# A change to a kernel

A Trainium2 kernel in Tile for eight cores. Each change is traced through the code before it is run; then its result is given, and at the end why.

## The reference

~~~python
import math
import jax, jax.numpy as jnp
from jax import lax
import numpy as np
D_MODEL = 1024
BATCH = 1
SEQ = 1024
DEPTH = 2
N_A = max(1, DEPTH // 2)
N_B = DEPTH - N_A
D_RNN = 1280
RNN_BLOCKS = 10
RNN_BW = D_RNN // RNN_BLOCKS
CONV_WIDTH = 4
LRU_C = 8.0
N_HEADS = 8
QK_NOPE = 128
QK_ROPE = 64
V_DIM = 128
KV_RANK = 256
Q_RANK = 384
ROPE_THETA = 10000.0
Q_BLOCK = 128
ATTN_SCALE = (QK_NOPE + QK_ROPE) ** -0.5
EPS = 1e-6
kernel_name = "yoco_rglru_mla_hybrid"
def rms_norm(x, g):
    xf = x.astype(jnp.float32)
    y = xf * lax.rsqrt(jnp.mean(xf * xf, axis=-1, keepdims=True) + EPS)
    return (y * g.astype(jnp.float32)).astype(x.dtype)
def rope_tables(seq_len):
    pos = jnp.arange(seq_len, dtype=jnp.float32)
    inv = ROPE_THETA ** (-jnp.arange(0, QK_ROPE, 2, dtype=jnp.float32) / QK_ROPE)
    ang = pos[:, None] * inv[None, :]
    return jnp.cos(ang), jnp.sin(ang)
def apply_rope(x, cos, sin):
    xf = x.astype(jnp.float32)
    x1, x2 = jnp.split(xf, 2, axis=-1)
    out = jnp.concatenate([x1 * cos - x2 * sin, x2 * cos + x1 * sin], axis=-1)
    return out.astype(x.dtype)
def causal_depthwise_conv(x, w, b):
    c = x.shape[-1]
    y = lax.conv_general_dilated(
        x, w[:, None, :].astype(x.dtype), window_strides=(1,),
        padding=[(CONV_WIDTH - 1, 0)], dimension_numbers=("NWC", "WIO", "NWC"),
        feature_group_count=c)
    return y + b
def _lin_combine(left, right):
    a1, b1 = left
    a2, b2 = right
    return a1 * a2, a2 * b1 + b2
def rglru_layer(x, norm_g, w_in, conv_w, conv_b, w_rg, b_rg, w_ig, b_ig, lam, w_out):
    bsz, seq, _ = x.shape
    h = rms_norm(x, norm_g)
    u = h @ w_in
    xb, gate = u[..., :D_RNN], u[..., D_RNN:]
    xb = causal_depthwise_conv(xb, conv_w, conv_b)
    xblk = xb.reshape(bsz, seq, RNN_BLOCKS, RNN_BW)
    r = jax.nn.sigmoid(jnp.einsum("bsnc,ncd->bsnd", xblk, w_rg).reshape(bsz, seq, D_RNN) + b_rg)
    i = jax.nn.sigmoid(jnp.einsum("bsnc,ncd->bsnd", xblk, w_ig).reshape(bsz, seq, D_RNN) + b_ig)
    log_a = -LRU_C * r.astype(jnp.float32) * jax.nn.softplus(-lam.astype(jnp.float32))
    a = jnp.exp(log_a)
    bterm = jnp.sqrt(-jnp.expm1(2.0 * log_a)) * (i * xb).astype(jnp.float32)
    _, hs = lax.associative_scan(_lin_combine, (a, bterm), axis=1)
    y = hs.astype(x.dtype) * jax.nn.silu(gate)
    return y @ w_out
def mla_shared_kv(x_stream, norm_kv, w_dkv, kv_norm, w_uk, w_uv, cos, sin):
    h = rms_norm(x_stream, norm_kv)
    ckr = h @ w_dkv
    c_kv = rms_norm(ckr[..., :KV_RANK], kv_norm)
    k_rope = apply_rope(ckr[..., KV_RANK:], cos[None], sin[None])
    k_nope = jnp.einsum("bsc,chd->bshd", c_kv, w_uk)
    v = jnp.einsum("bsc,chd->bshd", c_kv, w_uv)
    return k_nope, k_rope, v
def causal_block_attention(q_nope, q_rope, k_nope, k_rope, v):
    bsz, seq, nh, _ = q_nope.shape
    nb = seq // Q_BLOCK
    qn = q_nope.reshape(bsz, nb, Q_BLOCK, nh, QK_NOPE).transpose(1, 0, 2, 3, 4)
    qr = q_rope.reshape(bsz, nb, Q_BLOCK, nh, QK_ROPE).transpose(1, 0, 2, 3, 4)
    kpos = jnp.arange(seq)
    def one_block(args):
        qn_b, qr_b, bi = args
        s = jnp.einsum("bqhd,bkhd->bhqk", qn_b, k_nope, preferred_element_type=jnp.float32)
        s = s + jnp.einsum("bqhr,bkr->bhqk", qr_b, k_rope, preferred_element_type=jnp.float32)
        s = s * ATTN_SCALE
        qpos = bi * Q_BLOCK + jnp.arange(Q_BLOCK)
        mask = kpos[None, :] <= qpos[:, None]
        s = jnp.where(mask[None, None], s, -jnp.inf)
        p = jax.nn.softmax(s, axis=-1)
        return jnp.einsum("bhqk,bkhd->bqhd", p.astype(v.dtype), v)
    o = lax.map(one_block, (qn, qr, jnp.arange(nb)))
    return o.transpose(1, 0, 2, 3, 4).reshape(bsz, seq, nh, V_DIM)
def mla_layer(x, norm_g, w_in, q_norm, w_uq, w_out, k_nope, k_rope, v, cos, sin):
    bsz, seq, _ = x.shape
    h = rms_norm(x, norm_g)
    u = h @ w_in
    c_q = rms_norm(u[..., :Q_RANK], q_norm)
    gate = u[..., Q_RANK:]
    q = jnp.einsum("bsc,chd->bshd", c_q, w_uq)
    q_nope = q[..., :QK_NOPE]
    q_rope = apply_rope(q[..., QK_NOPE:], cos[None, :, None], sin[None, :, None])
    o = causal_block_attention(q_nope, q_rope, k_nope, k_rope, v)
    y = o.reshape(bsz, seq, N_HEADS * V_DIM) * jax.nn.silu(gate)
    return y @ w_out
def setup_float32(seed: int = 0) -> dict:
    key = jax.random.key(0)
    ks = jax.random.split(key, 24)
    f32 = jnp.float32
    nrm = lambda k, shape, fan_in: jax.random.normal(k, shape, f32) * (fan_in ** -0.5)
    gain = lambda k, shape: 1.0 + 0.02 * jax.random.normal(k, shape, f32)
    small = lambda k, shape: 0.01 * jax.random.normal(k, shape, f32)
    u = jax.random.uniform(ks[8], (N_A, D_RNN), f32, 0.9, 0.999)
    a0 = u ** (1.0 / LRU_C)
    lam = jnp.log(a0) - jnp.log1p(-a0)
    return {
        "x": jax.random.normal(ks[0], (BATCH, SEQ, D_MODEL), f32),
        "norm_a": gain(ks[1], (N_A, D_MODEL)),
        "w_in_a": nrm(ks[2], (N_A, D_MODEL, 2 * D_RNN), D_MODEL),
        "conv_w": nrm(ks[3], (N_A, CONV_WIDTH, D_RNN), CONV_WIDTH),
        "conv_b": small(ks[4], (N_A, D_RNN)),
        "w_rg": nrm(ks[5], (N_A, RNN_BLOCKS, RNN_BW, RNN_BW), RNN_BW),
        "b_rg": small(ks[6], (N_A, D_RNN)),
        "w_ig": nrm(ks[7], (N_A, RNN_BLOCKS, RNN_BW, RNN_BW), RNN_BW),
        "b_ig": small(ks[9], (N_A, D_RNN)),
        "lru_lambda": lam,
        "w_out_a": nrm(ks[10], (N_A, D_RNN, D_MODEL), D_RNN),
        "norm_kv": gain(ks[11], (D_MODEL,)),
        "w_dkv": nrm(ks[12], (D_MODEL, KV_RANK + QK_ROPE), D_MODEL),
        "kv_norm": gain(ks[13], (KV_RANK,)),
        "w_uk": nrm(ks[14], (KV_RANK, N_HEADS, QK_NOPE), KV_RANK),
        "w_uv": nrm(ks[15], (KV_RANK, N_HEADS, V_DIM), KV_RANK),
        "norm_b": gain(ks[16], (N_B, D_MODEL)),
        "w_in_b": nrm(ks[17], (N_B, D_MODEL, Q_RANK + N_HEADS * V_DIM), D_MODEL),
        "q_norm": gain(ks[18], (N_B, Q_RANK)),
        "w_uq": nrm(ks[19], (N_B, Q_RANK, N_HEADS, QK_NOPE + QK_ROPE), Q_RANK),
        "w_out_b": nrm(ks[20], (N_B, N_HEADS * V_DIM, D_MODEL), N_HEADS * V_DIM),
        "final_norm": gain(ks[21], (D_MODEL,)),
    }
def reference_float32(x, norm_a, w_in_a, conv_w, conv_b, w_rg, b_rg, w_ig, b_ig, lru_lambda, w_out_a,
              norm_kv, w_dkv, kv_norm, w_uk, w_uv,
              norm_b, w_in_b, q_norm, w_uq, w_out_b, final_norm):
    seq = x.shape[1]
    cos, sin = rope_tables(seq)
    k_nope = k_rope = v = None
    for layer in range(DEPTH):
        if layer < N_A:
            x = x + rglru_layer(x, norm_a[layer], w_in_a[layer], conv_w[layer], conv_b[layer],
                                w_rg[layer], b_rg[layer], w_ig[layer], b_ig[layer],
                                lru_lambda[layer], w_out_a[layer])
        else:
            if layer == N_A:
                k_nope, k_rope, v = mla_shared_kv(x, norm_kv, w_dkv, kv_norm, w_uk, w_uv, cos, sin)
            j = layer - N_A
            x = x + mla_layer(x, norm_b[j], w_in_b[j], q_norm[j], w_uq[j], w_out_b[j],
                              k_nope, k_rope, v, cos, sin)
    return rms_norm(x, final_norm)
_drawn_inputs = setup_float32
def setup_float32(seed=0):
    import zlib
    import numpy as np
    out = dict(_drawn_inputs(seed))
    spreads = {}
    factors = {'norm_a': 5.453,
     'b_rg': 8.0,
     'b_ig': 8.0,
     'norm_kv': 8.0,
     'kv_norm': 8.0,
     'norm_b': 8.0,
     'q_norm': 8.0,
     'final_norm': 2.748}
    for name, (base, spread) in spreads.items():
        noise = np.random.default_rng([zlib.crc32(name.encode()), seed]).standard_normal(out[name].shape)
        drawn = base * np.exp(spread * noise) if base else spread * noise
        out[name] = __import__('jax').numpy.asarray(drawn.astype(out[name].dtype))
    for name, factor in factors.items():
        out[name] = (out[name] * factor).astype(out[name].dtype)
    return out
def setup_inputs():
    return {k: jnp.asarray(v).astype(jnp.bfloat16) for k, v in setup_float32(0).items()}
def reference(**inputs):
    out = reference_float32(**{k: v.astype(jnp.float32) for k, v in inputs.items()})
    return jax.tree.map(lambda v: v.astype(jnp.bfloat16), out)
~~~

## The kernel

This version passes the check below. Parts that the changes do not touch are left out, as marked.

~~~python
import numpy as np
from concourse import mybir, bass
import concourse.tile as tile
from concourse import replica_groups as rg
ACT = mybir.ActivationFunctionType
OP = mybir.AluOpType
AX = mybir.AxisListType
BF = mybir.dt.bfloat16
F32 = mybir.dt.float32
F16 = mybir.dt.float16
G8 = [list(range(8))]
ALL = ("core_a", "core_b", "hbm")
S = 1024
D = 1024
R = 1280
EPS = 1e-6
SCALE = (128 + 64) ** -0.5
# ... lines 18 to 48 left out
def _peer(arm, rank):
    base = arm.logical - arm.logical % 8
    phys = rg.logical_to_physical_core_id(base + rank, 0)
    ca = rg.CoreAddress.from_physical(phys)
    return ca.pnc, ca.rid, rg.get_dma_mask_from_physical(arm.pa.phys, phys)
def _engines(mask):
    return bin(mask).count("1")
def kernel(tc, ins, outs):
# ... lines 57 to 61 left out
    V, A, P, T, SY = nc.vector, nc.scalar, nc.gpsimd, nc.tensor, nc.sync
    E = mybir.EngineType
    with tc.sbuf_pool(name="sb", bufs=1) as sb:
        la_cm = tc.sbuf_pool(name="la", bufs=1)
        la = la_cm.__enter__()
        pa_cm = tc.psum_pool(name="pa", bufs=8)
        pp = pa_cm.__enter__()
        def bank(name, shape=(128, 512), dt=F32):
            return pp.tile(list(shape), dt, name=name, tag="bank")
        pid = SY.partition_id()
        vpid = V.partition_id()
        ppid = P.partition_id()
        pown0 = (ppid % 2) * 128
        own0 = (vpid % 2) * 128
        oth0 = 128 - own0
        xo = la.tile([128, 2, D], BF, name="xo")
        for a in range(2):
            SY.dma_start(out=xo[:, a, :], in_=ins["x"][0, bass.ds((pid // 2) * 256 + 128 * a, 128), :])
        xh = la.tile([3, D], BF, name="xh")
        SY.dma_start(out=xh[:], in_=ins["x"][0, bass.ds((((pid // 2) + 3) % 4) * 256 + 253, 3), :])
        pct = sb.tile([128, 137], F32, name="pct")
        SY.dma_start(out=pct[:], in_=pc_d[bass.ds(pid, 1), :, :].rearrange("a p f -> (a p) f"))
        lamr = la.tile([5, 128], BF, name="lamr")
        A.dma_start(out=lamr[:], in_=ins["lru_lambda"][0].rearrange("(t p) -> t p", p=128))
        ident = sb.tile([128, 128], F16, name="ident")
        A.dma_start(out=ident[:], in_=id_d[:, :])
# ... lines 88 to 93 left out
        rows = {}
# ... lines 95 to 122 left out
        SY.dma_start(out=wrg[:], in_=ins["w_rg"][0].rearrange("n c d -> c n d"))
        SY.dma_start(out=wig[:], in_=ins["w_ig"][0].rearrange("n c d -> c n d"))
        load_win(640, 1280, 1280)
        woa = sb.tile([128, 5, D], BF, name="woa")
        SY.dma_start(out=woa[:], in_=ins["w_out_a"][0].rearrange("(k p) n -> p k n", p=128))
        wdkv = la.tile([128, 8, 320], BF, name="wdkv")
        SY.dma_start(out=wdkv[:], in_=ins["w_dkv"][:, :].rearrange("(k p) n -> p k n", p=128))
        wib = sb.tile([128, 8, 1408], BF, name="wib")
        SY.dma_start(out=wib[:, :, 0:384], in_=ins["w_in_b"][0, :, 0:384].rearrange("(k p) n -> p k n", p=128))
        wuk = sb.tile([128, 2, 128], BF, name="wuk")
        SY.dma_start(out=wuk[:], in_=ins["w_uk"][:, 0, :].rearrange("(k p) n -> p k n", p=128))
        wuv = sb.tile([128, 2, 128], BF, name="wuv")
        SY.dma_start(out=wuv[:], in_=ins["w_uv"][:, 0, :].rearrange("(k p) n -> p k n", p=128))
        wuq = sb.tile([128, 3, 256], BF, name="wuq")
        uq = ins["w_uq"][0, :, 0, :].rearrange("(k p) n -> p k n", p=128)
        SY.dma_start(out=wuq[:, :, 0:192], in_=uq)
        SY.dma_start(out=wuq[:, :, 192:224], in_=uq[:, :, 160:192])
        SY.dma_start(out=wuq[:, :, 224:256], in_=uq[:, :, 128:160])
        def load_wib(c0, c1):
            SY.dma_start(out=wib[:, :, c0:c1], in_=ins["w_in_b"][0, :, c0:c1].rearrange("(k p) n -> p k n", p=128))
        load_wib(384, 640)
        identb = sb.tile([128, 128], BF, name="identb")
        mhalf = sb.tile([128, 2], F32, name="mhalf")
        V.memset(mhalf[:], -0.5)
        def powm(out, ms, eps=EPS):
            n, p = out.shape[1], out.shape[0]
            if eps:
                P.tensor_scalar(ms, ms, eps, None, op0=OP.add)
            P.tensor_tensor(out, ms, mhalf[0:p, 0:n], op=OP.pow)
        ms_cm = tc.manual_schedule(engines={E.Activation, E.PE, E.DVE, E.Pool, E.SP})
# ... lines 153 to 159 stand in the diff
        def spin(n, w=512):
            pw0 = bank("pw0")
            for k in range(n):
                T.matmul(pw0[:, 0:w], lhsT=ones[:, 0:128], rhs=ones[:, 0:w], start=True, stop=True)
        spin(5)
        plam = bank("plam", (128, 8), BF)
# ... lines 166 to 185 stand in the diff
            a, b = rows[nm]
            return prm[:, a:b]
        spin(5)
        ppar = bank("ppar", (128, 64), BF)
        T.transpose(ppar[:], par[:], identb[0:64, 0:64])
        spin(2)
# ... lines 192 to 205 stand in the diff
        for t in (0, 4):
# ... lines 207 to 231 stand in the diff
        tl = la.tile([128, NT, TW], F32, name="tl")
        sv = la.tile([128, NT, TW], F16, name="sv")
        ix = la.tile([128, NT, TW], F16, name="ix")
        qx = la.tile([128, NT, TW], F16, name="qx")
        pf = la.tile([128, NT, TW], F16, name="pf")
        bt = la.tile([128, NT, TW], F16, name="bt")
        hs = la.tile([128, NT, TW], F16, name="hs")
# ... lines 239 to 263 stand in the diff
                T.matmul(pc[:, 0:TW], lhsT=diag[:, t, j, :], rhs=xb[:, t, j:j + TW], start=(j == 0), stop=(j == 3))
            V.tensor_scalar(xc[:, t, :], pc[:, 0:TW], prms("cb")[:, t:t + 1], None, op0=OP.add)
        def decay(t):
            V.scalar_tensor_tensor(qx[:, t, :], av[:, t, :], 1.0, ix[:, t, :], op0=OP.add, op1=OP.mult)
            V.tensor_tensor_scan(pf[:, t, :], av[:, t, :], zero[:], 1.0, op0=OP.mult, op1=OP.add)
        def mm_gates(t):
            pr = bank("pr")
            T.matmul(pr[:, 0:TW], lhsT=wrg[:, t, :], rhs=xc[:, t, :], start=True, stop=True)
            pi = bank("pi")
# ... lines 273 to 280 stand in the diff
        def mm_gate(t):
            pg = bank("pg")
            for k in range(8):
                T.matmul(pg[:, 0:TW], lhsT=win[:, k, 640 + 128 * t:768 + 128 * t], rhs=hT[:, k, 3:259], start=(k == 0), stop=(k == 7))
            pgs[t] = pg
        mm_xb(0)
# ... lines 287 to 303 stand in the diff
        decay(3)
        for t in range(NT):
            mm_gate(t)
        ppar2 = bank("ppar2", (128, 32), BF)
        T.transpose(ppar2[:], par2[:], identb[0:32, 0:32])
        decay(NT - 1)
        for t in range(NT):
            A.activation(sv[:, t, :], tl[:, t, :], ACT.Sqrt, scale=0.25)
        for t in range(NT):
            A.activation(sg[:, t, :], pgs[t][:, 0:TW], ACT.Silu)
# ... lines 314 to 322 stand in the diff
            inp(P, t)
        for t in range(NT):
            if t in (0, 2):
                inp(V, t)
            V.tensor_tensor_scan(hs[:, t, :], av[:, t, :], bt[:, t, :], 0.0, op0=OP.mult, op1=OP.add)
        V.tensor_copy(csrc[:, 5:10].unsqueeze(2), hs[:, :, TW - 1:TW])
        xres = sb.tile([128, D], BF, name="xres")
        with tc.collective(replica_groups=G8, shared_outs=[cg[:]], sems=1, alternate_barrier_sems=True) as cc:
            inc = cc.remote_dma_broadcast_einops(cg[:], csrc[:], remote_sem=cc.sems[0], repeat="R p f -> S p R f")
            P.tensor_copy(xres[:], xo[:, bass.ds(ppid % 2, 1), :].rearrange("p a f -> p (a f)"))
            cc.wait_inc(cc.sems[0], inc, acquire=[cg[:]])
# ... lines 334 to 343 stand in the diff
            A.activation(wdkvn[:, k, :], wdkv[:, k, :], ACT.Copy, scale=prms("nkv")[:, k:k + 1])
        pw = bank("pw")
# ... lines 346 to 360 stand in the diff
        cs = la.tile([128, NT, 5], F32, name="cs")
        V.tensor_tensor_scan(cs[:].rearrange("p t c -> p (t c)"), ca[:].rearrange("p t c -> p (t c)"),
                             ch[:].rearrange("p t c -> p (t c)"), 0.0, op0=OP.mult, op1=OP.add)
# ... lines 364 to 416 stand in the diff
        V.tensor_scalar(rtab[:], pct[:, 0:128], rs1[:], None, op0=OP.mult)
        pkv = bank("pkv")
        for k in range(8):
            T.matmul(pkv[:, 0:320], lhsT=hT2[k // 4][:, k % 4, :], rhs=wdkvn[:, k, :], start=(k == 0), stop=(k == 7))
        pq = bank("pq")
        for k in range(8):
            T.matmul(pq[:, 0:384], lhsT=hT2[k // 4][:, k % 4, :], rhs=wibn[:, k, :], start=(k == 0), stop=(k == 7))
        la_cm.__exit__(None, None, None)
        at_cm = tc.sbuf_pool(name="at", bufs=1, reuse_waits="tile")
        at = at_cm.__enter__()
        msl = at.tile([128, 2], F32, name="msl")
        rsl = at.tile([128, 2], F32, name="rsl")
        ckr = at.tile([128, 384], F16, name="ckr")
# ... lines 430 to 434 left out
        def latent(ps, n, j):
            A.activation(sq[:, 0:n], ps[:, 0:n], ACT.Square, scale=n ** -0.5, accum_out=msl[:, j:j + 1])
            V.scalar_tensor_tensor(msl[:, j:j + 1], msx[:], EPS, msl[:, j:j + 1], op0=OP.mult, op1=OP.add)
            powm(rsl[:, j:j + 1], msl[:, j:j + 1], 0.0)
        def send_t(src, dst):
            pt = bank("pt3", (128, 3, 128), F16)
# ... lines 441 to 445 left out
        def gate_mm(i0, i1):
            for i in range(i0, i1):
                hh, k = divmod(i, 8)
# ... lines 449 to 453 left out
        gq = at.tile([128, 3, 8, 128], F16, name="gq")
        with tc.collective(replica_groups=G8, shared_outs=[gkv[:], gq[:]], sems=2, alternate_barrier_sems=True) as cc:
            latent(pkv, 256, 0)
            for k in range(4):
                A.activation(hb[:, k, :], hT2[0][:, k, :], ACT.Copy, scale=prms("nb")[:, k:k + 1])
            V.tensor_tensor(kt1[:], pkv[:, 256:320], rtab[:, 0:64], op=OP.mult)
            V.tensor_tensor(kt2[:, 0:32], pkv[:, 288:320], rtab[:, 64:96], op=OP.mult)
            V.tensor_tensor(kt2[:, 32:64], pkv[:, 256:288], rtab[:, 96:128], op=OP.mult)
            V.tensor_tensor(ckr[:, 256:320], kt1[:], kt2[:], op=OP.add)
            V.tensor_tensor(ckr[:, 320:384], kt1[:], kt2[:], op=OP.add)
            gate_mm(0, 1)
            V.tensor_scalar(ckr[:, 0:256], pkv[:, 0:256], rsl[:, 0:1], None, op0=OP.mult)
            latent(pq, 384, 1)
            for k in range(4, 8):
                A.activation(hb[:, k, :], hT2[1][:, k - 4, :], ACT.Copy, scale=prms("nb")[:, k:k + 1])
            send_t(ckr, skv)
            gate_mm(1, 6)
            V.tensor_scalar(cq[:], pq[:, 0:384], rsl[:, 1:2], None, op0=OP.mult)
            send_t(cq, scq)
            i1 = cc.remote_dma_broadcast_einops(gkv[:], skv[:], remote_sem=cc.sems[0], repeat="R p t f -> S p t R f")
# ... lines 474 to 482 stand in the diff
        wob = at.tile([128, 8, D], BF, name="wob")
        SY.dma_start(out=wob[:], in_=ins["w_out_b"][0].rearrange("(k p) n -> p k n", p=128))
        fn = at.tile([128, D], BF, name="fn")
        SY.dma_start(out=fn[:], in_=ins["final_norm"][:].unsqueeze(0).to_broadcast([128, D]))
        wukn = at.tile([128, 2, 128], F16, name="wukn")
        wuvn = at.tile([128, 2, 128], F16, name="wuvn")
        wuqn = at.tile([128, 3, 256], F16, name="wuqn")
        for k in range(2):
            V.tensor_scalar(wukn[:, k, :], wuk[:, k, :], prms("kvn")[:, k:k + 1], None, op0=OP.mult)
            V.tensor_scalar(wuvn[:, k, :], wuv[:, k, :], prms("kvn")[:, k:k + 1], None, op0=OP.mult)
        for k in range(3):
            V.tensor_scalar(wuqn[:, k, :], wuq[:, k, :], prms("qn")[:, k:k + 1], None, op0=OP.mult)
        vv = at.tile([128, 8, 128], F16, name="vv")
        mq = at.tile([128, 128], BF, name="mq")
        P.memset(mq[:], 0.0)
        P.affine_select(out=mq[:], in_=mq[:], pattern=[[-1, 128]], compare_op=OP.is_ge, fill=-1e30, base=0, channel_multiplier=1)
        kT = at.tile([128, S], F16, name="kT")
        kr = gkv[:, 2, :, :].rearrange("p r f -> p (r f)")
        qTa = at.tile([128, S], F16, name="qTa")
        qra = at.tile([128, S], F16, name="qra")
        qr = [qra[:, 128 * i:128 * i + 128] for i in range(8)]
        gate_act(0)
        expw = at.tile([128, 1], F32, name="expw")
        psk = [bank("pk") for _ in range(2)]
        for hh in range(2):
            for k in range(2):
                T.matmul(psk[hh][:], lhsT=wukn[:, k, :], rhs=gkv[:, k, 4 * hh:4 * hh + 4, :].rearrange("p r f -> p (r f)"), start=(k == 0), stop=(k == 1))
        A.activation(kT[:, 0:512], psk[0][:], ACT.Copy)
        V.tensor_copy(kT[:, 512:1024], psk[1][:])
        gate_mm(13, 16)
        gate_act(1)
        A.activation(expw[:], mhalf[:, 0:1], ACT.Exp)
        pa_cm.__exit__(None, None, None)
        pb_cm = tc.psum_pool(name="pb", bufs=2, reuse_waits="tile")
        pb = pb_cm.__enter__()
        def vals(hh):
            ps = pb.tile([128, 4, 128], F32, name="pv", tag="flip")
            for b4 in range(4):
# ... lines 521 to 540 stand in the diff
        den = at.tile([128, 8], F32, name="den")
        rd = at.tile([128, 8], F32, name="rd")
        def q_of(i):
            return qTa[:, 128 * i:128 * i + 128]
        def score_mm(*blocks):
            pst = pb.tile([128, 1024], F32, name="s1")
            for n, i in enumerate(blocks):
                nk = (i + 1) * 128
                ps = pst[:, 512 * n:]
                npc = 1 if nk <= 512 else 2
                for pcx in range(npc):
                    k0 = 512 * pcx
                    w = min(512, nk - k0)
                    last = pcx == npc - 1
                    T.matmul(ps[:, k0:k0 + w], lhsT=q_of(i), rhs=kT[:, k0:k0 + w], start=True, stop=False)
                    T.matmul(ps[:, k0:k0 + w], lhsT=qr[i], rhs=kr[:, k0:k0 + w], start=False, stop=not last)
# ... lines 557 to 578 stand in the diff
            for i in blocks:
                for j in range(i + 1):
# ... lines 581 to 632 stand in the diff
                T.matmul(pfs[h][:, 0:256], lhsT=identb[:], rhs=src[:, 256 * h:256 * h + 256], start=st, stop=False)
        pw2 = pb.tile([128, 512], F32, name="pw2", tag="misc")
        for k in range(4):
            T.matmul(pw2[:], lhsT=wob[:, k, 0:128], rhs=wob[:, k, 0:512], start=True, stop=True)
        with tc.collective(replica_groups=G8, shared_outs=[go[:]], sems=1, alternate_barrier_sems=True) as cc:
            inc = cc.remote_dma_broadcast_einops(go[:], so[:], remote_sem=cc.sems[0], rearrange="R p S f -> S p R f")
            cc.wait_inc(cc.sems[0], inc, acquire=[go[:]])
        y2 = at.tile([128, D], F16, name="y2")
        yT = at.tile([128, 8, 128], F16, name="yT")
        for g in range(2):
            V.tensor_tensor(y2[:, 512 * g:512 * g + 512], go[:, 4 * g:4 * g + 4, :].rearrange("p r f -> p (r f)"), sgb[:, 512 * g:512 * g + 512], op=OP.mult)
            pt = pb.tile([128, 4, 128], F16, name="pt4", tag="misc")
            for k4 in range(4):
                T.transpose(pt[:, k4, :], y2[:, 512 * g + 128 * k4:512 * g + 128 * k4 + 128], ident[:])
            if g == 0:
                A.activation(yT[:, 4 * g:4 * g + 4, :], pt[:], ACT.Copy)
            else:
                V.tensor_copy(yT[:, 4 * g:4 * g + 4, :], pt[:])
        with tc.collective(replica_groups=G8, shared_outs=[g_[:] for g_ in gob], sems=4, alternate_barrier_sems=True) as cc:
            xf = at.tile([128, D], F32, name="xf")
            ms3 = at.tile([128, 4], F32, name="ms3")
            for h in range(4):
                c = slice(256 * h, 256 * h + 256)
                ps = pfs[h][:, 0:256]
# ... lines 657 to 668 left out
            for arm in tc.SwitchCoreId([E.Pool], n=128):
                me = arm.logical % 8
                if me:
                    pnc, rid, mask = _peer(arm, 0)
                    for h in range(4):
                        cc.remote_dma(gob[h][:, me, :], ob[h][:], remote_sem=cc.sems[h], pid=pnc, routing_id=rid, dma_engine_mask=mask)
                else:
                    cc.wait_entry_barrier(synchronizes=[g_[:] for g_ in gob])
# ... lines 677 to 679 left out
                    for h in range(4):
                        cc.wait_inc(cc.sems[h], tot, acquire=[gob[h][:]])
# ... lines 682 to 689 left out
~~~

## The check

Each version is built for the chip and then run in the instruction-level simulator with its race detector on. The run must end, and the outputs must be finite and agree with the reference within bounds. A version can fail by a data race, a semaphore race, a deadlock, NaN or inf, wrong values, a read of memory that it has not written, or a refusal by the build. The simulator fills memory that was never written with NaN and refuses most reads of bytes that still belong to an earlier tile. Tile gives a tile its slot at its first write; tiles of one tag take their slots in the order in which the code first writes them, while other ready work may be reordered; a deadlock over slots is found when the kernel is built.

## Change 1, to the kernel above

~~~diff
--- before.py
+++ after.py
@@ -153,7 +153,8 @@
         ms_cm.__enter__()
         sq = sb.tile([128, D], F32, name="sq")
         sqv = la.tile([128, D], BF, name="sqv")
-        msa = la.tile([128, 2], F32, name="msa")
+        msa = la.tile([128, 1], F32, name="msa")
+        msb = la.tile([128, 1], F32, name="msb")
         msh = la.tile([3, 1], F32, name="msh")
         sqh = la.tile([3, D], F32, name="sqh")
         V.tensor_copy(identb[:], ident[:])
@@ -166,20 +167,18 @@
         T.transpose(plam[:, 0:5], lamr[:], identb[0:5, 0:5])
         lam = la.tile([128, 5], F32, name="lam")
         V.tensor_copy(lam[:], plam[:, 0:5])
-        sp0 = la.tile([128, 5], F32, name="sp0")
-        sp1 = la.tile([128, 5], F32, name="sp1")
         nsp = la.tile([128, 5], F32, name="nsp")
-        nsp2 = la.tile([128, 5], F32, name="nsp2")
-        A.activation(sp0[:], lam[:], ACT.Abs)
-        A.activation(sp0[:], sp0[:], ACT.Exp, scale=-1.0)
-        V.tensor_scalar(sp1[:], lam[:], -1.0, 0.0, op0=OP.mult, op1=OP.max)
-        V.scalar_tensor_tensor(sqv[:], xo[:, 0, :], 1.0 / 1024.0, xo[:, 0, :], op0=OP.mult, op1=OP.mult, accum_out=msa[:, 0:1])
-        A.activation(sq[:], xo[:, 1, :], ACT.Square, scale=1.0 / 32.0, accum_out=msa[:, 1:2])
+        A.activation(nsp[:], lam[:], ACT.Softplus, scale=-1.0)
+        A.activation(sq[:], xo[:, 0, :], ACT.Square, scale=1.0 / 32.0, accum_out=msa[:])
         A.activation(sqh[:], xh[:], ACT.Square, scale=1.0 / 32.0, accum_out=msh[:])
-        A.activation(sp0[:], sp0[:], ACT.Ln, bias=1.0)
+        warm = la.tile([128, 1], F32, name="warm")
+        A.activation(warm[:], mhalf[:, 0:1], ACT.Tanh)
+        V.scalar_tensor_tensor(sqv[:], xo[:, 1, :], 1.0 / 1024.0, xo[:, 1, :], op0=OP.mult, op1=OP.mult, accum_out=msb[:])
         rstd = la.tile([128, 2], F32, name="rstd")
         rstdh = la.tile([3, 1], F32, name="rstdh")
-        powm(rstd[:], msa[:])
+        powm(rstd[:, 0:1], msa[:])
+        V.tensor_scalar(msb[:], msb[:], EPS, None, op0=OP.add)
+        powm(rstd[:, 1:2], msb[:], 0.0)
         powm(rstdh[:], msh[:])
         prm = sb.tile([128, 96], F32, name="prm")
         def prms(nm):
@@ -192,14 +191,11 @@
         rx = sb.tile([128, 1], F32, name="rx")
         rx32 = sb.tile([128, 1], F32, name="rx32")
         rx2e = sb.tile([128, 1], F32, name="rx2e")
+        xn = la.tile([128, 2, D], F16, name="xn")
+        V.tensor_scalar(xn[:, 0, :], xo[:, 0, :], rstd[:, 0:1], None, op0=OP.mult)
         V.tensor_copy(prm[:, 0:64], ppar[:])
-        hb2 = la.tile([128, 10], F32, name="hb2")
-        V.tensor_scalar(hb2[:], prm[:, rows["brg"][0]:rows["big"][1]], 0.5, None, op0=OP.mult)
-        xn = la.tile([128, 2, D], F16, name="xn")
-        for a in range(2):
-            V.tensor_scalar(xn[:, a, :], xo[:, a, :], rstd[:, a:a + 1], None, op0=OP.mult)
+        V.tensor_scalar(xn[:, 1, :], xo[:, 1, :], rstd[:, 1:2], None, op0=OP.mult)
         xhn = la.tile([3, D], F16, name="xhn")
-        V.tensor_scalar(xhn[:], xh[:], rstdh[:], pct[0:3, 136:137], op0=OP.mult, op1=OP.mult)
         cw = prms("cw")
         NT, TW = 5, 256
         diag = la.tile([128, 5, 4, 128], BF, name="diag")
@@ -207,25 +203,29 @@
             for j in range(4):
                 P.tensor_scalar(diag[:, t, j, :], identb[:], cw[:, j * 5 + t:j * 5 + t + 1], None, op0=OP.mult)
         hT = la.tile([128, 8, 259], F16, name="hT")
-        pts = [bank("pt", (128, 4, 256), F16) for _ in range(2)]
+        pts = [[bank("pt", (128, 4, 128), F16) for _ in range(2)] for _ in range(2)]
         for a in range(2):
             for k in range(8):
-                T.transpose(pts[k // 4][:, k % 4, 128 * a:128 * a + 128], xn[:, a, 128 * k:128 * k + 128], ident[:])
+                T.transpose(pts[a][k // 4][:, k % 4, :], xn[:, a, 128 * k:128 * k + 128], ident[:])
         pth = bank("pth", (128, 8, 4), F16)
         spin(2, 256)
         for k in range(8):
             T.transpose(pth[:, k, 0:3], xhn[:, 128 * k:128 * k + 128], ident[0:3, 0:3])
         spin(4, 256)
         na = prms("na").unsqueeze(2)
-        for h in range(2):
-            V.tensor_tensor(hT[:, 2 * h:2 * h + 2, 3:259], pts[0][:, 2 * h:2 * h + 2, :], na[:, 2 * h:2 * h + 2].to_broadcast([128, 2, 256]), op=OP.mult)
-        for k in range(4, 8):
-            A.activation(hT[:, k, 3:259], pts[1][:, k - 4, :], ACT.Copy, scale=prms("na")[:, k:k + 1])
-        warm = la.tile([128, 1], F32, name="warm")
-        A.activation(warm[:], mhalf[:, 0:1], ACT.Tanh)
+        for a in range(2):
+            c = slice(3 + 128 * a, 131 + 128 * a)
+            V.tensor_tensor(hT[:, 0:4, c], pts[a][0][:], na[:, 0:4].to_broadcast([128, 4, 128]), op=OP.mult)
+            if a == 0:
+                V.tensor_scalar(xhn[:], xh[:], rstdh[:], pct[0:3, 136:137], op0=OP.mult, op1=OP.mult)
+            for k in range(4, 8):
+                A.activation(hT[:, k, c], pts[a][1][:, k - 4, :], ACT.Copy, scale=prms("na")[:, k:k + 1])
         V.tensor_tensor(hT[:, :, 0:3], pth[:, :, 0:3], na.to_broadcast([128, 8, 3]), op=OP.mult)
+        hb2 = la.tile([128, 10], F32, name="hb2")
+        V.tensor_scalar(hb2[:], prm[:, rows["brg"][0]:rows["big"][1]], 0.5, None, op0=OP.mult)
         xb = la.tile([128, NT, 259], F16, name="xb")
         xc = la.tile([128, NT, TW], F16, name="xc")
+        L = la.tile([128, NT, TW], F32, name="L")
         thr = la.tile([128, NT, TW], F32, name="thr")
         thi = la.tile([128, NT, TW], F16, name="thi")
         av = la.tile([128, NT, TW], F32, name="av")
@@ -239,25 +239,30 @@
         sg = la.tile([128, NT, TW], F16, name="sg")
         ya = sb.tile([128, NT, 128], F16, name="ya")
         yb = sb.tile([128, NT, 128], F16, name="yb")
-        u = sb.tile([128, NT, TW], F16, name="u")
-        w = la.tile([128, NT, TW], F16, name="w")
+        yt = la.tile([128, NT, 128], F16, name="yt")
         zero = la.tile([128, TW], F16, name="zero")
         V.memset(zero[:], 0.0)
-        V.tensor_tensor(nsp[:], sp0[:], sp1[:], op=OP.add)
+        V.tensor_scalar(nsp[:], nsp[:], 2.0, None, op0=OP.mult)
         for t in (1, 2, 3):
             for j in range(4):
                 V.tensor_scalar(diag[:, t, j, :], identb[:], cw[:, j * 5 + t:j * 5 + t + 1], None, op0=OP.mult)
-        V.tensor_scalar(nsp2[:], nsp[:], -4.0, None, op0=OP.mult)
-        V.tensor_scalar(nsp[:], nsp[:], 2.0, None, op0=OP.mult)
+        V.tensor_copy(rx[:], rstd[:, bass.ds(vpid % 2, 1)])
+        V.scalar_tensor_tensor(rx2e[:], rx[:], EPS, rx[:], op0=OP.mult, op1=OP.mult)
+        V.tensor_scalar(rx32[:], rx[:], 1.0 / 32.0, None, op0=OP.mult)
         ca = la.tile([128, NT, 5], F32, name="ca")
         ch = la.tile([128, NT, 5], F32, name="ch")
         csrc = la.tile([128, 10], F32, name="csrc")
         cg = la.tile([128, 8, 10], F32, name="cg")
+        pxb = {}
+        def xb_copy(t):
+            A.activation(xb[:, t, :], pxb[t][:, 0:259], ACT.Copy)
         def mm_xb(t):
             ps = bank("xbps")
             for k in range(8):
                 T.matmul(ps[:, 0:259], lhsT=win[:, k, 128 * t:128 * t + 128], rhs=hT[:, k, :], start=(k == 0), stop=(k == 7))
-            A.activation(xb[:, t, :], ps[:, 0:259], ACT.Copy)
+            pxb[t] = ps
+            if t < 3:
+                xb_copy(t)
         def mm_conv(t):
             pc = bank("pc")
             for j in range(4):
@@ -273,8 +278,14 @@
             T.matmul(pi[:, 0:TW], lhsT=wig[:, t, :], rhs=xc[:, t, :], start=True, stop=True)
             A.activation(thr[:, t, :], pr[:, 0:TW], ACT.Tanh, scale=0.5, bias=hb2[:, t:t + 1])
             A.activation(thi[:, t, :], pi[:, 0:TW], ACT.Tanh, scale=0.5, bias=hb2[:, NT + t:NT + t + 1])
-            A.activation(av[:, t, :], thr[:, t, :], ACT.Exp, scale=nsp2[:, t:t + 1], bias=nsp2[:, t:t + 1])
-            A.activation(tl[:, t, :], thr[:, t, :], ACT.Tanh, scale=nsp[:, t:t + 1], bias=nsp[:, t:t + 1])
+            V.tensor_scalar(L[:, t, :], thr[:, t, :], 1.0, nsp[:, t:t + 1], op0=OP.add, op1=OP.mult)
+            if t + 3 < NT:
+                xb_copy(t + 3)
+            A.activation(av[:, t, :], L[:, t, :], ACT.Exp, scale=-2.0)
+            A.activation(tl[:, t, :], L[:, t, :], ACT.Tanh)
+            if t == NT - 1:
+                V.scalar_tensor_tensor(ix[:, t, :], thi[:, t, :], 1.0, xc[:, t, :], op0=OP.add, op1=OP.mult)
+                return
             P.tensor_tensor(ix[:, t, :], thi[:, t, :], xc[:, t, :], op=OP.mult)
             P.tensor_tensor(ix[:, t, :], ix[:, t, :], xc[:, t, :], op=OP.add)
         pgs = {}
@@ -287,17 +298,17 @@
         mm_xb(1)
         mm_conv(0)
         mm_xb(2)
-        mm_gates(0)
         mm_conv(1)
         mm_xb(3)
+        mm_gates(0)
+        mm_conv(2)
+        mm_xb(4)
         mm_gates(1)
-        mm_conv(2)
         decay(0)
-        mm_xb(4)
+        mm_conv(3)
         mm_gates(2)
-        mm_conv(3)
+        decay(1)
         mm_conv(4)
-        decay(1)
         mm_gates(3)
         decay(2)
         mm_gates(4)
@@ -314,9 +325,7 @@
         V.memset(ca[:], 0.0)
         V.memset(ch[:], 0.0)
         V.tensor_copy(csrc[:, 0:5].unsqueeze(2), pf[:, :, TW - 1:TW])
-        V.tensor_copy(rx[:], rstd[:, bass.ds(vpid % 2, 1)])
-        V.scalar_tensor_tensor(rx2e[:], rx[:], EPS, rx[:], op0=OP.mult, op1=OP.mult)
-        V.tensor_scalar(rx32[:], rx[:], 1.0 / 32.0, None, op0=OP.mult)
+        V.tensor_copy(prm[:, 64:96], ppar2[:])
         def inp(eng, t):
             eng.tensor_tensor(bt[:, t, :], sv[:, t, :], qx[:, t, :], op=OP.mult)
         for t in (1, 3, 4):
@@ -334,10 +343,11 @@
         fence = sb.tile([1, 10], F32, name="fence")
         SY.dma_start(out=fence[:], in_=cg[0:1, 0, :])
         load_wib(640, 1024)
+        u = la.tile([128, NT, 128], F16, name="u")
+        w = la.tile([128, NT, 128], F16, name="w")
         for t in range(NT):
-            V.tensor_tensor(u[:, t, :], hs[:, t, :], sg[:, t, :], op=OP.mult)
-        V.tensor_tensor(w[:], pf[:], sg[:], op=OP.mult)
-        V.tensor_copy(prm[:, 64:96], ppar2[:])
+            V.tensor_tensor(u[:, t, :], hs[:, t, bass.ds(oth0, 128)], sg[:, t, bass.ds(oth0, 128)], op=OP.mult)
+        V.tensor_tensor(w[:], pf[:, :, bass.ds(oth0, 128)], sg[:, :, bass.ds(oth0, 128)], op=OP.mult)
         wdkvn = sb.tile([128, 8, 320], F16, name="wdkvn")
         wibn = sb.tile([128, 8, 384], F16, name="wibn")
         for k in range(8):
@@ -346,15 +356,14 @@
         for t in range(NT):
             for k in range(2):
                 T.matmul(pw[:], lhsT=hs[:, t, 128 * k:128 * k + 128], rhs=woa[:, t, 512 * k:512 * k + 512], start=True, stop=True)
-        poa = [bank("poa") for _ in range(2)]
-        pob = [bank("pob") for _ in range(2)]
-        uoth = sb.tile([128, NT, 128], F16, name="uoth")
-        V.tensor_copy(uoth[:], u[:, :, bass.ds(oth0, 128)])
+        CS = ((0, 512), (512, 768), (768, 1024))
+        poa = [bank("poa", (128, c1 - c0)) for c0, c1 in CS]
+        pob = [bank("pob", (128, c1 - c0)) for c0, c1 in CS]
         for k in range(NT):
-            for hh in range(2):
-                T.matmul(poa[hh][:], lhsT=uoth[:, k, :], rhs=woa[:, k, 512 * hh:512 * hh + 512], start=(k == 0), stop=False)
-        for hh in range(2):
-            T.matmul(pob[hh][:], lhsT=identb[:], rhs=xres[:, 512 * hh:512 * hh + 512], start=True, stop=False)
+            for j, (c0, c1) in enumerate(CS):
+                T.matmul(poa[j][:], lhsT=u[:, k, :], rhs=woa[:, k, c0:c1], start=(k == 0), stop=False)
+        for j, (c0, c1) in enumerate(CS):
+            T.matmul(pob[j][:], lhsT=identb[:], rhs=xres[:, c0:c1], start=True, stop=False)
         cgv = cg[:].rearrange("p (c g) x -> p g x c", g=2)[:, bass.ds(vpid % 2, 1)]
         V.tensor_copy(ca[:, :, 1:5], cgv[:, :, 0:5, :].rearrange("p g t c -> p (g t) c"))
         V.tensor_copy(ch[:, :, 1:5], cgv[:, :, 5:10, :].rearrange("p g t c -> p (g t) c"))
@@ -364,53 +373,56 @@
         carry = la.tile([128, NT], F32, name="carry")
         V.tensor_copy(carry[:].unsqueeze(2), cs[:, :, bass.ds(vpid // 2, 1)])
         for t in range(NT):
-            V.tensor_scalar(ya[:, t, :], w[:, t, bass.ds(oth0, 128)], carry[:, t:t + 1], None, op0=OP.mult)
+            V.tensor_scalar(ya[:, t, :], w[:, t, :], carry[:, t:t + 1], None, op0=OP.mult)
         for t in range(NT):
-            V.scalar_tensor_tensor(yb[:, t, :], w[:, t, bass.ds(own0, 128)], carry[:, t:t + 1], u[:, t, bass.ds(own0, 128)], op0=OP.mult, op1=OP.add)
+            V.scalar_tensor_tensor(yt[:, t, :], pf[:, t, bass.ds(own0, 128)], carry[:, t:t + 1], hs[:, t, bass.ds(own0, 128)], op0=OP.mult, op1=OP.add)
+            V.tensor_tensor(yb[:, t, :], yt[:, t, :], sg[:, t, bass.ds(own0, 128)], op=OP.mult)
+        snd = [sb.tile([128, c1 - c0], F16, name=f"snd{c0}") for c0, c1 in CS]
+        rcv = [sb.tile([128, c1 - c0], F16, name=f"rcv{c0}") for c0, c1 in CS]
+        for j, (c0, c1) in enumerate(CS):
+            for k in range(NT):
+                T.matmul(poa[j][:], lhsT=ya[:, k, :], rhs=woa[:, k, c0:c1], start=False, stop=(k == NT - 1))
+            A.activation(snd[j][:], poa[j][:], ACT.Copy)
+        with tc.collective(replica_groups=G8, shared_outs=[r_[:] for r_ in rcv], sems=3, alternate_barrier_sems=True) as cc:
+            for arm in tc.SwitchCoreId([E.Pool], n=128):
+                pnc, rid, mask = _peer(arm, (arm.logical % 8) ^ 1)
+                for j in range(3):
+                    cc.remote_dma(rcv[j][:], snd[j][:], remote_sem=cc.sems[j], pid=pnc, routing_id=rid, dma_engine_mask=mask)
+                for j in range(3):
+                    cc.wait_inc(cc.sems[j], _engines(mask), acquire=[rcv[j][:]])
         for k in range(8):
             V.tensor_scalar(wibn[:, k, :], wib[:, k, 0:384], prms("nb")[:, k:k + 1], None, op0=OP.mult)
-        snd = [sb.tile([128, 512], F16, name=f"snd{h}") for h in range(2)]
-        rcv = [sb.tile([128, 512], F16, name=f"rcv{h}") for h in range(2)]
-        for hh in range(2):
-            for k in range(NT):
-                T.matmul(poa[hh][:], lhsT=ya[:, k, :], rhs=woa[:, k, 512 * hh:512 * hh + 512], start=False, stop=(k == NT - 1))
-            A.activation(snd[hh][:], poa[hh][:], ACT.Copy)
-        with tc.collective(replica_groups=G8, shared_outs=[rcv[0][:], rcv[1][:]], sems=2, alternate_barrier_sems=True) as cc:
-            for arm in tc.SwitchCoreId([E.Pool], n=128):
-                pnc, rid, mask = _peer(arm, (arm.logical % 8) ^ 1)
-                for hh in range(2):
-                    cc.remote_dma(rcv[hh][:], snd[hh][:], remote_sem=cc.sems[hh], pid=pnc, routing_id=rid, dma_engine_mask=mask)
-                for hh in range(2):
-                    cc.wait_inc(cc.sems[hh], _engines(mask), acquire=[rcv[hh][:]])
         fenceb = sb.tile([1, 16], F16, name="fenceb")
-        SY.dma_start(out=fenceb[:], in_=rcv[1][0:1, 0:16])
+        SY.dma_start(out=fenceb[:], in_=rcv[2][0:1, 0:16])
         load_wib(1024, 1408)
         qt = sb.tile([128, S], F16, name="qt")
         SY.dma_start(out=qt[:], in_=qt_d[:, :])
         x1h = sb.tile([128, D], BF, name="x1h")
         x1l = sb.tile([128, D], BF, name="x1l")
         n16 = sb.tile([128, D], F16, name="n16")
-        ms2 = sb.tile([128, 2], F32, name="ms2")
+        ms2 = sb.tile([128, 3], F32, name="ms2")
         hT2 = [sb.tile([128, 4, 128], F16, name=f"hT2_{h}") for h in range(2)]
         hb = sb.tile([128, 8, 128], F16, name="hb")
-        for k in range(NT):
-            for hh in range(2):
-                T.matmul(pob[hh][:], lhsT=yb[:, k, :], rhs=woa[:, k, 512 * hh:512 * hh + 512], start=False, stop=False)
+        for j, (c0, c1) in enumerate(CS):
+            for k in range(NT):
+                T.matmul(pob[j][:], lhsT=yb[:, k, :], rhs=woa[:, k, c0:c1], start=False, stop=False)
+        for j in range(3):
+            T.matmul(pob[j][:], lhsT=ident[:], rhs=rcv[j][:], start=False, stop=True)
+        V.tensor_scalar(n16[:, 0:512], pob[0][:], rx[:], None, op0=OP.mult)
+        V.tensor_scalar(n16[:, 512:768], pob[1][:], rx[:], None, op0=OP.mult)
+        A.activation(n16[:, 768:1024], pob[2][:], ACT.Copy, scale=rx[:])
         for hh in range(2):
-            T.matmul(pob[hh][:], lhsT=ident[:], rhs=rcv[hh][:], start=False, stop=True)
-        V.tensor_scalar(n16[:, 0:512], pob[0][:], rx[:], None, op0=OP.mult)
-        A.activation(n16[:, 512:1024], pob[1][:], ACT.Copy, scale=rx[:])
-        for hh in range(2):
-            c = slice(512 * hh, 512 * hh + 512)
             pt = bank("pt2", (128, 4, 128), F16)
             for k4 in range(4):
                 T.transpose(pt[:, k4, :], n16[:, 512 * hh + 128 * k4:512 * hh + 128 * k4 + 128], ident[:])
             V.tensor_copy(hT2[hh][:], pt[:])
-            A.activation(sq[:, c], pob[hh][:], ACT.Square, scale=rx32[:], accum_out=ms2[:, hh:hh + 1])
-        for hh in range(2):
-            A.activation(x1h[:, 512 * hh:512 * hh + 512], pob[hh][:], ACT.Copy)
+        for j, (c0, c1) in enumerate(CS):
+            A.activation(sq[:, c0:c1], pob[j][:], ACT.Square, scale=rx32[:], accum_out=ms2[:, j:j + 1])
+        for j, (c0, c1) in enumerate(CS):
+            A.activation(x1h[:, c0:c1], pob[j][:], ACT.Copy)
         msx = sb.tile([128, 1], F32, name="msx")
         V.scalar_tensor_tensor(msx[:], ms2[:, 0:1], rx2e[:], ms2[:, 1:2], op0=OP.add, op1=OP.add)
+        V.tensor_tensor(msx[:], msx[:], ms2[:, 2:3], op=OP.add)
         rs1 = sb.tile([128, 1], F32, name="rs1")
         powm(rs1[:], msx[:], 0.0)
         rtab = sb.tile([128, 128], F32, name="rtab")
@@ -474,9 +486,8 @@
             i2 = cc.remote_dma_broadcast_einops(gq[:], scq[:], remote_sem=cc.sems[1], repeat="R p t f -> S p t R f")
             cc.wait_inc(cc.sems[0], i1, acquire=[gkv[:]])
             cc.wait_inc(cc.sems[1], i2, acquire=[gq[:]])
-        for hh in range(2):
-            c = slice(512 * hh, 512 * hh + 512)
-            V.tensor_tensor(x1l[:, c], pob[hh][:], x1h[:, c], op=OP.subtract)
+        for j, (c0, c1) in enumerate(CS):
+            V.tensor_tensor(x1l[:, c0:c1], pob[j][:], x1h[:, c0:c1], op=OP.subtract)
         gate_mm(6, 13)
         fence2 = at.tile([1, 16], F16, name="fence2")
         SY.dma_start(out=fence2[:], in_=gq[0:1, 0, 0, 0:16])
@@ -521,20 +532,19 @@
                 for k in range(2):
                     T.matmul(ps[:, b4, :], lhsT=gkv[:, k, 4 * hh + b4, :], rhs=wuvn[:, k, :], start=(k == 0), stop=(k == 1))
             return ps
-        def queries(p, direct):
-            c = slice(256 * p, 256 * p + 256)
+        def q_mm(b0, nb):
             ps = [pb.tile([128, 512], F32, name="pqq", tag="misc") for _ in range(2)]
             for j in (1, 0):
                 for k in range(3):
-                    T.matmul(ps[j][:, 0:256], lhsT=wuqn[:, k, 128 * j:128 * j + 128],
-                             rhs=gq[:, k, 2 * p:2 * p + 2, :].rearrange("p r f -> p (r f)"), start=(k == 0), stop=(k == 2))
-            if direct:
-                V.tensor_tensor(qra[:, c], ps[1][:, 0:256], qt[:, c], op=OP.mult)
-            else:
-                qc = at.tile([128, 256], F16, name="qc", bufs=2)
-                A.activation(qc[:], ps[1][:, 0:256], ACT.Copy)
-                P.tensor_tensor(qra[:, c], qc[:], qt[:, c], op=OP.mult)
-            A.activation(qTa[:, c], ps[0][:, 0:256], ACT.Copy)
+                    T.matmul(ps[j][:, 0:128 * nb], lhsT=wuqn[:, k, 128 * j:128 * j + 128],
+                             rhs=gq[:, k, b0:b0 + nb, :].rearrange("p r f -> p (r f)"), start=(k == 0), stop=(k == 2))
+            return ps, slice(128 * b0, 128 * (b0 + nb)), 128 * nb
+        def q_rope_v(ps, c, n):
+            V.tensor_tensor(qra[:, c], ps[1][:, 0:n], qt[:, c], op=OP.mult)
+        def q_rope_p(ps, c, n):
+            qc = at.tile([128, 512], F16, name="qc")
+            A.activation(qc[:, 0:n], ps[1][:, 0:n], ACT.Copy)
+            P.tensor_tensor(qra[:, c], qc[:, 0:n], qt[:, c], op=OP.mult)
         so = at.tile([128, 8, 128], F16, name="so")
         go = at.tile([128, 8, 128], F16, name="go")
         pxs, pTs = {}, {}
@@ -557,22 +567,20 @@
                     if last:
                         T.matmul(ps[:, nk - 128:nk], lhsT=identb[:], rhs=mq[:], start=False, stop=True)
             return pst
-        def softmax(pst, *blocks):
-            nms = []
+        nms = {}
+        def row_max(pst, *blocks):
             for n, i in enumerate(blocks):
                 mx = at.tile([128, 1], F32, name="mx", bufs=4)
                 V.reduce_max(mx[:], pst[:, 512 * n:512 * n + (i + 1) * 128], axis=AX.X)
-                nm = at.tile([128, 1], F32, name="nm", bufs=4)
-                V.tensor_scalar(nm[:], mx[:], -SCALE, None, op0=OP.mult)
-                nms.append(nm)
+                nms[i] = at.tile([128, 1], F32, name="nm", bufs=4)
+                V.tensor_scalar(nms[i][:], mx[:], -SCALE, None, op0=OP.mult)
+        def expo(pst, *blocks):
             for n, i in enumerate(blocks):
                 nk = (i + 1) * 128
                 px = at.tile([128, 1024], F16, name="px", bufs=4)
-                A.activation(px[:, 0:nk], pst[:, 512 * n:512 * n + nk], ACT.Exp, scale=SCALE, bias=nms[n][:], accum_out=den[:, i:i + 1])
+                A.activation(px[:, 0:nk], pst[:, 512 * n:512 * n + nk], ACT.Exp, scale=SCALE, bias=nms[i][:], accum_out=den[:, i:i + 1])
                 pxs[i] = px
-        def scores(*blocks):
-            softmax(score_mm(*blocks), *blocks)
-        def flip(*blocks):
+        def flip_mm(*blocks):
             pt = pb.tile([128, 8, 128], F16, name="pt5", tag="flip")
             pT = at.tile([128, 8, 128], F16, name="pT", bufs=4)
             at0 = 0
@@ -581,52 +589,92 @@
                     T.transpose(pt[:, at0 + j, :], pxs[i][:, 128 * j:128 * j + 128], ident[:])
                 pTs[i] = pT[:, at0:at0 + i + 1, :]
                 at0 += i + 1
+            return pt, pT, at0, blocks
+        def flip_v(pt, pT, at0, blocks):
+            V.tensor_copy(pT[:, 0:min(4, at0), :], pt[:, 0:min(4, at0), :])
             for i in blocks:
                 V.reciprocal(rd[:, i:i + 1], den[:, i:i + 1])
-            V.tensor_copy(pT[:, 0:min(4, at0), :], pt[:, 0:min(4, at0), :])
-            if at0 > 4:
-                A.activation(pT[:, 4:at0, :], pt[:, 4:at0, :], ACT.Copy)
+        def flip_a(pt, pT, at0, blocks):
+            A.activation(pT[:, 4:at0, :], pt[:, 4:at0, :], ACT.Copy)
+        pov = {}
         def values(i):
             po = pb.tile([128, 128], F32, name="pov", tag="misc")
             for j in range(i + 1):
                 T.matmul(po[:], lhsT=pTs[i][:, j, :], rhs=vv[:, j, :], start=(j == 0), stop=(j == i))
-            if i % 2:
-                A.activation(so[:, i, :], po[:], ACT.Copy, scale=rd[:, i:i + 1])
+            pov[i] = po
+        def so_out(i, eng):
+            if eng is A:
+                A.activation(so[:, i, :], pov[i][:], ACT.Copy, scale=rd[:, i:i + 1])
             else:
-                V.tensor_scalar(so[:, i, :], po[:], rd[:, i:i + 1], None, op0=OP.mult)
+                V.tensor_scalar(so[:, i, :], pov[i][:], rd[:, i:i + 1], None, op0=OP.mult)
         ob = [at.tile([128, 256], BF, name=f"ob{h}") for h in range(4)]
         gob = [at.tile([128, 8, 256], BF, name=f"gob{h}") for h in range(4)]
         for h in range(4):
             P.memset(gob[h][:], 0.0)
-        queries(3, True)
+        q3 = q_mm(6, 2)
+        q_rope_v(*q3)
+        V.tensor_copy(qTa[:, q3[1]], q3[0][0][:, 0:256])
         pv = vals(0)
         A.activation(vv[:, 0:4, :], pv[:], ACT.Copy)
         s7 = score_mm(7)
-        queries(2, False)
-        softmax(s7, 7)
-        scores(6)
+        q2 = q_mm(4, 2)
+        q_rope_p(*q2)
+        A.activation(qTa[:, q2[1]], q2[0][0][:, 0:256], ACT.Copy)
+        s6 = score_mm(6)
+        row_max(s7, 7)
+        expo(s7, 7)
+        row_max(s6, 6)
+        q1 = q_mm(0, 4)
+        V.tensor_copy(qTa[:, q1[1]], q1[0][0][:])
+        expo(s6, 6)
+        q_rope_p(*q1)
+        s5 = score_mm(5)
+        f7 = flip_mm(7)
+        row_max(s5, 5)
+        flip_v(*f7)
+        flip_a(*f7)
+        expo(s5, 5)
+        s4 = score_mm(4)
         pv = vals(1)
+        f6 = flip_mm(6)
+        row_max(s4, 4)
         V.tensor_copy(vv[:, 4:8, :], pv[:])
-        flip(7)
-        scores(5)
-        queries(1, False)
-        flip(6)
-        scores(4)
+        expo(s4, 4)
+        flip_v(*f6)
+        flip_a(*f6)
+        s32 = score_mm(3, 2)
         values(7)
-        queries(0, False)
-        flip(5)
-        scores(3, 2)
+        f5 = flip_mm(5)
+        row_max(s32, 3, 2)
+        so_out(7, A)
+        flip_a(*f5)
+        flip_v(*f5)
+        expo(s32, 3, 2)
+        s10 = score_mm(1, 0)
         values(6)
-        flip(4)
-        scores(1, 0)
+        f4 = flip_mm(4)
+        so_out(6, V)
+        row_max(s10, 1, 0)
+        flip_v(*f4)
+        flip_a(*f4)
         values(5)
-        flip(3, 2)
+        so_out(5, V)
+        expo(s10, 1, 0)
+        f32_ = flip_mm(3, 2)
         values(4)
-        flip(1, 0)
+        flip_v(*f32_)
+        flip_a(*f32_)
+        so_out(4, V)
+        f10 = flip_mm(1, 0)
+        flip_v(*f10)
         values(3)
+        so_out(3, A)
         values(2)
+        so_out(2, V)
         values(1)
+        so_out(1, A)
         values(0)
+        so_out(0, V)
         pfs = [pb.tile([128, 512], F32, name=f"pfin{h}", tag=("s1", "s1", "flip", "flip")[h]) for h in range(4)]
         for h in range(4):
             for src, st in ((x1h, True), (x1l, False)):
~~~

### Trace

1. Hunks in order.
   - Statistics: `msa` becomes one column, and `msb` is new.
   - Softplus chain: `sp0`, `sp1` and `nsp2` go. One `ACT.Softplus` writes `nsp`, and `warm` moves up.
   - Normalised rows: `xn` is split per `a`. `hb2` moves down. The write of `xhn` leaves its old place.
   - Transposes: `pts` becomes four "bank" tiles. The `hT` evacuation runs per `a`, and the `xhn` write is put inside that loop. `L` is new.
   - Constants and copies: `nsp` is scaled, `rx*` moves up, `yt` is new, and `pxb`/`xb_copy` are added.
   - Gates and call order: `mm_gates` uses `L`, and the calls are reordered.
   - `ppar2` copy moves up; `u` and `w` become halves.
   - `poa`/`pob` become three banks each; `snd`/`rcv` become three tiles with three semaphores; `ms2` gets three columns; `x1l` is cut by `CS`.
   - Attention: `q_mm`, `row_max`, `expo`, `flip_*` and `so_out` are split, and the call sequence is new (tags "s1", "flip", "misc").

2. Statistics. `powm(rstd[:, 0:1], msa[:])` has n=1 and takes `mhalf[0:128, 0:1]`, adding EPS. `msb` gets EPS on the Vector engine, then `powm(..., 0.0)` skips the add. Both columns of `rstd` are written before `xn` reads them. `msh` and `rstdh` are unchanged. This closes.

3. Softplus algebra. With sp = softplus(-lam), `nsp` becomes 2·sp and `L = (thr + 1)·2·sp`. Then `Exp` with scale -2 gives exp(-4·sp·(1+thr)), which the old `nsp2` scale and bias gave. `Tanh(L)` equals the old tanh(nsp·thr + nsp). Whether `ACT.Softplus` sits in a loadable table set is not settled: the Trainium skill does not name it in a set. This stays open as an unknown, not a finding.

4. `xhn`, followed in code order. The old order was: `xhn = la.tile(...)`, then `V.tensor_scalar(xhn[:], xh[:], rstdh[:], ...)`, then the transposes into `pth`. The new text has `xhn = la.tile([3, D], F16, name="xhn")` followed directly by `cw = prms("cw")`. The `diag` and `pts` loops come next. Then stands the context line `T.transpose(pth[:, k, 0:3], xhn[:, 128 * k:128 * k + 128], ident[0:3, 0:3])`, eight trips. Only later, under `for a in range(2):` with `if a == 0:`, comes `V.tensor_scalar(xhn[:], xh[:], rstdh[:], pct[0:3, 136:137], ...)`.

5. Could another line write `xhn` first? Every line between the `la.tile` call and the `pth` transposes is printed: `cw`, `NT, TW`, `diag` with its P loop, `hT`, `pts`, the `pts` transposes, `bank("pth", ...)`, `spin(2, 256)`. None writes `xhn`. `xhn` has a single writer, and it follows the read.

6. Could the Vector engine happen to run early enough? Tile records dependencies as instructions are traced, so the eight transposes have no earlier write to depend on. The later `V.tensor_scalar` is instead recorded as a write after those reads, so it is ordered behind them. The wanted edge is inverted, whatever the engine timing. Moreover a tile takes its slot at its first write, so at k=0 `xhn` has no written bytes behind it. The read therefore meets memory never written (NaN in the simulator) or a tile without a slot. This is certain on every schedule.

7. Where would the value go? `pth` feeds `V.tensor_tensor(hT[:, :, 0:3], pth[:, :, 0:3], ...)`, then columns 0..2 of `hT` in `mm_xb`, then the convolution. A read that slipped past the check would poison the outputs as well. The refusal of the read itself comes first.

8. `hb2` moved too. Its write reads `prm`, copied from `ppar` earlier, and its first reader is the `Tanh` in `mm_gates(0)`, later in the text. It closes there. `prm[:, 64:96]` is copied from `ppar2` before `prms("nkv")` scales `wdkvn`, also in order.

9. Do the delayed `xb_copy` calls reach their readers? `mm_xb(3)` leaves `pxb[3]` and `mm_gates(0)` copies it; `mm_conv(3)` comes after `mm_gates(1)`. `mm_gates(1)` copies t=4; `mm_conv(4)` comes after `mm_gates(2)`. `mm_conv(2)` reads `xb[2]`, copied inside `mm_xb(2)`. Closed.

10. The eight "bank" slots. Four `pts`, `pth` and the spins are all released by operations written before the gates. At the output stage, `poa` 3 + `pob` 3 + `pw` is 7, with `ppar2` already read. Later `pob` 3 + `pkv` + `pq` plus transposes: the two `pt2` and three `poa` are released by then, leaving three slots. How many `gate_mm` takes stands in left-out lines. No cycle shows in the printed part.

11. Exchange. `rcv[j]` gets its own `cc.sems[j]` and its own `wait_inc(..., acquire=[rcv[j][:]])`. The `ident` matmuls read `rcv[j]` after that acquire. The widths 512, 256 and 256 match `CS`. `msx` sums three `ms2` columns. Closed.

12. Attention slots. "s1" runs s7, s6, s5, s4, s32, s10: the third waits for `expo(s7, 7)`, written before `s5`, and the sixth for `expo(s4, 4)`, written before `s10`. "flip" runs pv, f7, pv, f6, f5, f4, f32_, f10: f6 waits for `flip_v(*f7)` and `flip_a(*f7)`, f4 for those of f6, f10 for those of f4, all earlier in the text. "misc": `values(5)` waits for `so_out(7, A)`, `values(4)` for `so_out(6, V)`, and `values(1)` for `so_out(3, A)`. `nm` with four buffers: nm3 waits for `expo(s7, 7)`, nm0 for `expo(s4, 4)`. Also `flip_v(*f10)` covers all three blocks, since at0 = 3. No cycle.

13. Weighing. The `pth` transposes read `xhn` before its only write, early and on every schedule. The Softplus table is only an unknown. A stop over the unwritten tile is expected, with NaN as the next form if the read were allowed.

Verdict before the run: it reads memory that it has not written, or goes out of bounds (chance of passing: 3 in 100).

### Result

The version produced NaN or inf.

~~~text
concourse.bass_interp.WorkerFailure: Worker process crashed during simulation: 1 (exit code 1), 2 (exit code 1), 3 (exit code 1), 4 (exit code 1), 5 (exit code 1), 6 (exit code 1), 7 (exit code 1), 8 (exit code 1)
Worker 1 raised bass_rust.NonfiniteError: pth_245 has 3072 nan elements, 100%
(The other workers' errors are in this exception's `raised`, and on stderr.)
~~~

## Trying a fix

Steps 4 to 6 found this fault. The message's 3072 NaN elements, 100%, are `pth` as one k of the loop writes it: 128 partitions by 8 by 3, read from unwritten `xhn`. The repair must put the write before the transposes, for instance beside its tile call.

~~~diff
--- before.py
+++ after.py
@@ -197,4 +197,5 @@
         V.tensor_scalar(xn[:, 1, :], xo[:, 1, :], rstd[:, 1:2], None, op0=OP.mult)
         xhn = la.tile([3, D], F16, name="xhn")
+        V.tensor_scalar(xhn[:], xh[:], rstdh[:], pct[0:3, 136:137], op0=OP.mult, op1=OP.mult)
         cw = prms("cw")
         NT, TW = 5, 256
@@ -217,6 +218,4 @@
             c = slice(3 + 128 * a, 131 + 128 * a)
             V.tensor_tensor(hT[:, 0:4, c], pts[a][0][:], na[:, 0:4].to_broadcast([128, 4, 128]), op=OP.mult)
-            if a == 0:
-                V.tensor_scalar(xhn[:], xh[:], rstdh[:], pct[0:3, 136:137], op0=OP.mult, op1=OP.mult)
             for k in range(4, 8):
                 A.activation(hT[:, k, c], pts[a][1][:, k - 4, :], ACT.Copy, scale=prms("na")[:, k:k + 1])
~~~

The transposes into `pth` now follow the only write of `xhn`, whose inputs `xh`, `rstdh` and `pct` are all written above. No tile or bank is added, and the failing version had already been built, so space and slots should hold. What the NaN may have hidden is `ACT.Softplus`, the three-part exchange and the new attention order; the last two close in the printed code, which leaves a pass likely. Chance of passing: 85 in 100.

The patched version passed the check.

The run confirms that the patch cures the fault by putting the write ahead of the reads; the patched version was not run on a chip. It gives up one placement of the change: the Vector engine's `xhn` write no longer stands between the two `hT` evacuations. The paragraph before the patch is wrong in "as one k of the loop writes it": one k writes 128 × 3 = 384 elements, and all eight write 128 × 8 × 3 = 3072.

## Why change 1 failed

Tile takes its dependencies from the order of the code: a read waits for writes that stand before it, and a write that stands later is ordered behind the read. The starting kernel wrote `xhn` before the `pth` transposes. Change 1 put its only write after them, so they read bytes never written, which the simulator fills with NaN.

On a chip (not run), the code itself gives harm: the transposes would take leftover SBUF bytes, and wrong values would enter the three leading columns of `hT` and the convolution.

The trace in hindsight. The fault was forecast; the failure came as NaN. Steps 4 to 6 decided it. Step 7 is false where it says "The refusal of the read itself comes first": the read ran, and NaN in `pth` stopped the run. Step 13 repeats it with "with NaN as the next form if the read were allowed". Step 6's alternative of a tile without a slot was a guess.

The patched version keeps `ACT.Softplus`, which settles step 3's doubt for build and simulator. It also keeps the bank use of step 10, which rested partly on left-out lines, and so settles that there.

To carry over. When a tile's write is moved later in the code, check in code order that it still precedes every read that needs its value, including reads by other engines left standing as unchanged context lines.
